# A change to a kernel

A Trainium2 kernel in Tile. Each change is traced through the code before it is run; then its result is given, and at the end why.

## The inputs

From the reference program:

~~~python
D_MODEL = 1024
BATCH = 1
SEQ = 1024
DEPTH = 2
CHUNK = 64
EPS = 1e-6
N_A = DEPTH // 2
N_B = DEPTH - N_A
A_CHUNK = 128
A_DFF = 2 * D_MODEL
A_GROUPS = 8
A_GROUP_DIM = A_DFF // A_GROUPS
B_HEADS = 16
B_HEAD_DIM = D_MODEL // B_HEADS
N_LEFT_CHUNKS = 8
BAND = (N_LEFT_CHUNKS + 1) * CHUNK
MAX_REL = 256
ATTN_SCALE = B_HEAD_DIM ** -0.5
NEG_INF = -1e30
FFN_HIDDEN = -(-8 * D_MODEL // (3 * 256)) * 256
kernel_name = "yoco_gmlp_chunked_relbias_attention_trunk"
_drawn_inputs = setup_inputs
def setup_inputs(seed: int = 0) -> dict:
    key = jax.random.key(seed)
    ks = jax.random.split(key, 18)
    return {
        "x": _normal(ks[0], (BATCH, SEQ, D_MODEL), 1.0),
        "a_norm": 1.0 + _normal(ks[1], (N_A, D_MODEL), 0.02),
        "a_w_in": _normal(ks[2], (N_A, D_MODEL, 2 * A_DFF), D_MODEL ** -0.5),
        "a_sgu_norm": 1.0 + _normal(ks[3], (N_A, A_DFF), 0.02),
        "a_w_spatial": _normal(ks[4], (N_A, A_GROUPS, A_CHUNK, A_CHUNK), A_CHUNK ** -0.5),
        "a_b_spatial": 1.0 + _normal(ks[5], (N_A, A_GROUPS, A_CHUNK), 0.1),
        "a_w_out": _normal(ks[6], (N_A, A_DFF, D_MODEL), A_DFF ** -0.5),
        "kv_norm": 1.0 + _normal(ks[7], (D_MODEL,), 0.02),
        "w_kv": _normal(ks[8], (D_MODEL, 2 * D_MODEL), D_MODEL ** -0.5),
        "b_norm": 1.0 + _normal(ks[9], (N_B, D_MODEL), 0.02),
        "b_w_q": _normal(ks[10], (N_B, D_MODEL, D_MODEL), D_MODEL ** -0.5),
        "b_rel_bias": _normal(ks[11], (N_B, B_HEADS, 2 * MAX_REL + 1), 0.1),
        "b_w_o": _normal(ks[12], (N_B, D_MODEL, D_MODEL), D_MODEL ** -0.5),
        "ffn_norm": 1.0 + _normal(ks[13], (DEPTH, D_MODEL), 0.02),
        "ffn_w_gate_up": _normal(ks[14], (DEPTH, D_MODEL, 2 * FFN_HIDDEN), D_MODEL ** -0.5),
        "ffn_w_down": _normal(ks[15], (DEPTH, FFN_HIDDEN, D_MODEL), FFN_HIDDEN ** -0.5),
        "final_norm": 1.0 + _normal(ks[16], (D_MODEL,), 0.02),
    }
def setup_inputs(seed=0):
    import zlib
    import numpy as np
    out = dict(_drawn_inputs(seed))
    spreads = {}
    factors = {'a_norm': 2.826,
     'a_sgu_norm': 6.062,
     'kv_norm': 8.0,
     'b_norm': 8.0,
     'b_rel_bias': 8.0,
     'ffn_norm': 3.338,
     'final_norm': 2.857}
    for name, (base, spread) in spreads.items():
        noise = np.random.default_rng([zlib.crc32(name.encode()), seed]).standard_normal(out[name].shape)
        drawn = base * np.exp(spread * noise) if base else spread * noise
        out[name] = __import__('jax').numpy.asarray(drawn.astype(out[name].dtype))
    for name, factor in factors.items():
        out[name] = (out[name] * factor).astype(out[name].dtype)
    return out
~~~

## The kernel

This version passes the check below. Parts that the changes do not touch are left out, as marked.

~~~python
from contextlib import ExitStack
import numpy as np
import concourse.bass as bass
import concourse.tile as tile
from concourse import mybir
from concourse.masks import make_identity
F32 = mybir.dt.float32
F32R = mybir.dt.float32r
I32 = mybir.dt.int32
AF = mybir.ActivationFunctionType
ALU = mybir.AluOpType
P = 128
D = 1024
S = 1024
KT = D // P
NTB = S // P
DFF_A = 2048
GA = 8
FF = 2816
FT = FF // P
NH = 16
HD = 64
NPAIR = NH // 2
WIN = 640
EPS = 1e-6
BIG = 3.0e38
MASK = 1.0e30
PBUFS = 4
FILL = 0.95
LAG = 2
HALF = (slice(0, 512), slice(512, 1024))
G_A, G_F0, G_F1, G_KV, G_B, G_FIN, G_SGU = 0, 8, 16, 24, 32, 40, 48
def _bc_mid(ap, n):
    return ap.rearrange("p (o c) -> p o c", o=1).broadcast_to([ap.shape[0], n, ap.shape[1]])
def _bc_last(ap, n):
    return ap.rearrange("p (c o) -> p c o", o=1).broadcast_to([ap.shape[0], ap.shape[1], n])
class Trunk:
    def __init__(self, tc, a, ctx):
        self.tc, self.nc, self.a, self.ctx = tc, tc.nc, a, ctx
        nc = self.nc
        cp = self.const = ctx.enter_context(tc.tile_pool(name="const", bufs=1))
        self.gv = cp.tile([P, 64], F32, name="gv")
        nc.sync.dma_start(self.gv, a["gv"])
        self.ident = cp.tile([P, P], F32, name="ident")
        make_identity(nc, self.ident)
        self.ones = cp.tile([P, P], F32, name="ones")
        nc.vector.memset(self.ones, 1.0)
        warm = cp.tile([P, 1], F32, name="warm")
        nc.scalar.activation(warm, self.ones[:, 0:1], AF.Gelu)
        self.rstdv = cp.tile([P, NTB], F32, name="rstdv")
        self.ss = cp.tile([P, NTB, 4], F32, name="ss")
        self.sst = cp.tile([P, NTB], F32, name="sst")
        for name in ("ms", "nt", "fr"):
            for _ in range(2):
                cp.tile([P, NTB], F32, name=name, bufs=2)
        cp.tile([P, NTB], F32, name="rstd")
        cp.tile([P, S], F32, name="rbc")
        cp.tile([P, 32], F32, name="pad")
        self.hp = ctx.enter_context(tc.tile_pool(name="h", bufs=1))
        self.wp = ctx.enter_context(tc.tile_pool(name="w", bufs=1))
# ... lines 61 to 63 left out
        self.NW = 4
    def pool(self, stack, name, bufs, psum=False, dram=False):
        kw = {}
        if psum:
            kw["space"] = bass.MemoryType.PSUM
        if dram:
            kw["space"] = bass.MemoryType.DRAM
        else:
            kw["reuse_waits"] = "tile"
        return stack.enter_context(self.tc.tile_pool(name=name, bufs=bufs, **kw))
    def prep_w(self, parts=1):
        nc = self.nc
        if self.wnext >= len(self.wlist):
            return
        src, gain = self.wlist[self.wnext]
        self.wnext += 1
        raw = self.wp.tile([P, 1024], F32, name="wraw", bufs=2)
        w = 1024 // parts
        for i in range(parts):
            nc.sync.dma_start(raw[:, i * w:(i + 1) * w], src[:, i * w:(i + 1) * w])
        if gain is not None:
            r3 = raw.rearrange("p (k c) -> p k c", k=KT)
            nc.gpsimd.tensor_tensor(r3, r3, _bc_last(self.gv[:, gain:gain + KT], P), ALU.mult)
        hi = self.wp.tile([P, 1024], F32R, name="whi", bufs=self.NW)
        lo = self.wp.tile([P, 1024], F32R, name="wlo", bufs=self.NW)
        for i in range(parts):
            c = slice(i * w, (i + 1) * w)
            self.split(hi[:, c], lo[:, c], raw[:, c])
        self.wq.append((hi, lo))
    def take_w(self):
        return self.wq.pop(0)
    def split(self, hi, lo, src):
        self.nc.scalar.copy(hi, src)
        self.nc.vector.tensor_tensor(lo, src, hi.bitcast(F32), ALU.subtract)
    def h_tiles(self, k):
        hi = self.hp.tile([P, S], F32R, name=f"hhi{k}")
        lo = self.hp.tile([P, S], F32R, name=f"hlo{k}")
        return hi, lo
    def scaled_split(self, x_t, k, gain):
        nc = self.nc
        hi, lo = self.h_tiles(k)
        if gain is None:
            self.split(hi, lo, x_t)
        else:
            g = self.gv[:, gain + k:gain + k + 1]
            nc.scalar.activation(hi, x_t, AF.Copy, scale=g)
            nc.vector.scalar_tensor_tensor(lo, x_t, g, hi.bitcast(F32), ALU.mult, ALU.subtract)
        return hi, lo
    def square_add(self, pool, acc, src, first, eng=None):
        nc = self.nc
        eng = eng or nc.gpsimd
        for o in range(0, src.shape[1], 512):
            w = min(512, src.shape[1] - o)
            c = slice(o, o + w)
            if first:
                nc.scalar.activation(acc[:, c], src[:, c], AF.Square)
            else:
                sq = pool.tile([P, w], F32, name="sq", bufs=2)
                nc.scalar.activation(sq, src[:, c], AF.Square)
                eng.tensor_tensor(acc[:, c], acc[:, c], sq, ALU.add)
    def square_back(self, pool, acc, src, first):
        nc = self.nc
        for c in HALF:
            sq = acc[:, c] if first else pool.tile([P, 512], F32, name="sq", bufs=2)
            nc.sync.dma_start(sq, src[:, c])
            nc.scalar.activation(sq, sq, AF.Square)
            if not first:
                nc.vector.tensor_tensor(acc[:, c], acc[:, c], sq, ALU.add)
    def rsqrt(self, pool, out, total, n):
        nc = self.nc
        w = out.shape[1]
        ms = self.const.tile([P, w], F32, name="ms", bufs=2)
        nc.vector.tensor_scalar(ms, total, 1.0 / n, EPS, ALU.mult, ALU.add)
        nc.vector.tensor_scalar(out.bitcast(I32), ms.bitcast(I32), -0.5, float(0x5F3759DF), ALU.mult, ALU.add)
        t = self.const.tile([P, w], F32, name="nt", bufs=2)
        for _ in range(3):
            nc.vector.tensor_tensor(t, ms, out, ALU.mult)
            nc.vector.scalar_tensor_tensor(t, t, -0.5, out, ALU.mult, ALU.mult)
            nc.vector.scalar_tensor_tensor(out, t, 1.5, out, ALU.add, ALU.mult)
    def stats(self, pool, st, acc, rstd):
        nc = self.nc
        w = acc.shape[1] // P
        for n in range(w):
            nc.tensor.matmul(st[:, n:n + 1], acc[:, n * P:(n + 1) * P], self.ones[:, 0:1], start=True, stop=True)
        self.rsqrt(pool, rstd, st[:, 0:w], D)
    def broadcast(self, pool, bc, rstd, out, tag=None):
        nc = self.nc
        w = rstd.shape[1]
        tag, bufs = tag or ("dg", 1)
        dg = pool.tile([P, w * P], F32, name="dg", tag=tag, bufs=bufs)
        nc.vector.tensor_tensor(
            dg.rearrange("p (n t) -> p n t", n=w), _bc_mid(self.ident, w), _bc_last(rstd, P), ALU.mult
        )
        nc.tensor.matmul(bc[:, 0:w * P], self.ones, dg, start=True, stop=True)
        if out is not None:
            nc.scalar.copy(out, bc[:, 0:w * P])
    def norm_input(self, pool, acc, x, gain):
        h = []
        for d in range(KT):
            h.append(self.scaled_split(x[d], d, gain))
        for d in range(KT):
            self.square_add(pool, acc, x[d], d == 0, self.nc.vector)
        return h
    def mm_cols(self, ps, w, h, kts=None):
        nc = self.nc
        whi, wlo = w
# ... lines 170 to 179 left out
    def mm_rows(self, psum, name, ws, ys, x, d, t):
        nc = self.nc
        last = len(ws) - 1
        ps = psum.tile([P, 512], F32, name=name)
        o = ps[:, 0:t.stop - t.start]
        c = slice(d * P, (d + 1) * P)
        for j, ((whi, wlo), (yhi, ylo)) in enumerate(zip(ws, ys)):
            for i, (wt, yt) in enumerate(((whi, yhi), (whi, ylo), (wlo, yhi))):
                nc.tensor.matmul(o, wt[:, c], yt[:, t], start=(j == 0 and i == 0), stop=(j == last and i == 2))
        nc.vector.tensor_tensor(x[d][:, t], x[d][:, t], o, ALU.add)
    def rows_all(self, psum, name, ws, ys, x):
        for d in range(KT):
            for s in range(2):
                self.mm_rows(psum, name, ws, ys, x, d, HALF[s])
    def run(self, stop=None):
# ... lines 195 to 211 left out
        with ExitStack() as xs:
            self.ps8 = self.pool(xs, "ps8", 8, psum=True)
            xp = self.pool(xs, "x", 1)
            x = [xp.tile([P, S], F32, name=f"x{d}") for d in range(KT)]
# ... lines 216 to 221 left out
            acc = self.const.tile([P, S], F32, name="rbc")
            h = self.norm_input(xp, acc, x, None)
            xr = self.pool(self.ctx, "xdram", 1, dram=True).tile([KT, P, S], F32, name="xr")
# ... lines 225 to 232 left out
    def dump(self, x):
        for d in range(KT):
            self.nc.sync.dma_start(self.a["out"][d], x[d])
    def mixer_a(self, x, xp):
        nc, a = self.nc, self.a
        with ExitStack() as st:
            dp = self.pool(st, "vdram", 1, dram=True)
            vd = dp.tile([GA, P, NTB, 256], F32, name="vd")
            cp = self.pool(st, "acst", 1)
            bbc = cp.tile([P, GA * P], F32, name="bbc")
            rstd = self.const.tile([P, NTB], F32, name="rstd")
            rstdv, ss = self.rstdv, self.ss
            psum = self.ps8
            wsr = cp.tile([P, GA, 2, P], F32R, name="wsr")
            acc = self.const.tile([P, S], F32, name="rbc")
            def bank():
                return psum.tile([P, 512], F32, name="ps")
            with ExitStack() as sv:
                tp = self.pool(sv, "avt", 1)
                ws = tp.tile([P, GA * P], F32, name="ws")
                h = [self.h_tiles(k) for k in range(KT)]
                def load_x(d, s):
                    t = HALF[s]
                    xt = x[d][:, t]
                    nc.scalar.dma_start(xt, a["xT"][d][:, t])
                    g = self.gv[:, G_A + d:G_A + d + 1]
                    hi, lo = h[d][0][:, t], h[d][1][:, t]
                    nc.scalar.activation(hi, xt, AF.Copy, scale=g)
                    nc.vector.scalar_tensor_tensor(lo, xt, g, hi.bitcast(F32), ALU.mult, ALU.subtract)
                    self.square_add(xp, acc[:, t], xt, d == 0)
# ... lines 263 to 270 left out
                for fb in range(4):
                    for half in range(2):
# ... lines 273 to 289 left out
                        for tt in range(4):
                            n = half * 4 + tt
                            vt = tp.tile([P, 512], F32, name="vt", bufs=4)
                            nc.scalar.activation(vt, ps[tt], AF.Gelu, scale=rstd[:, n:n + 1])
                            vsq = tp.tile([P, 512], F32, name="vsq", bufs=2)
# ... lines 295 to 298 left out
                        if fb == 0 and half == 1:
                            rbc = self.const.tile([P, S], F32, name="rbc")
# ... lines 301 to 310 left out
            with ExitStack() as su:
# ... lines 312 to 314 left out
                def prep_v(c, hf):
                    g, co = c // 2, (c % 2) * P
                    vr = up.tile([P, 4, P], F32, name="vr", bufs=2)
                    nc.sync.dma_start(vr, vd[g, :, hf * 4:hf * 4 + 4, co:co + P])
                    nc.vector.tensor_tensor(vr, vr, _bc_last(rstdv[:, hf * 4:hf * 4 + 4], P), ALU.mult)
                    vhi = up.tile([P, 4, P], F32R, name="vhi", bufs=2)
                    vlo = up.tile([P, 4, P], F32R, name="vlo", bufs=2)
                    self.split(vhi, vlo, vr)
                    vt[c, hf] = (vhi, vlo)
                def mix(c, n):
                    g, hf, m = c // 2, n // 4, n % 4
                    if n % 4 == 0:
                        pm["t"] = up.tile([P, 512], F32, name="mt", tag="t2", bufs=3)
# ... lines 328 to 344 left out
                    if hf == 0:
                        yt[c] = (yp.tile([P, S], F32R, name="yhi", bufs=3), yp.tile([P, S], F32R, name="ylo", bufs=3))
# ... lines 347 to 350 left out
                def do_u(c):
# ... lines 352 to 358 left out
                    u = up.tile([P, S], F32, name="u", bufs=2)
                    for s in range(2):
                        t = up.tile([P, 512], F32, name="ua", tag="t2", bufs=3)
# ... lines 362 to 383 left out
    def rows_late(self, psum, ws, ys, x, tok=HALF, done=None):
        nc = self.nc
        units = [(d, t) for t in tok for d in range(KT)] if done else [(d, t) for d in range(KT) for t in tok]
        for b in range(0, len(units), 8):
            us = units[b:b + 8]
            ps = [psum.tile([P, 512], F32, name="ps") for _ in us]
# ... lines 390 to 400 left out
    def ffn_slots(self, st, layer):
        hx = self.pool(st, f"hx{layer}", 1)
        hx.tile([P, 512], F32, name="pad")
        if layer == 0:
            tags = [(self.hp, f"hhi{i}") for i in range(8)] + [(self.hp, f"hlo{i}") for i in range(8)]
            tags += [(hx, f"hx_{i}") for i in range(12)]
        else:
            tags = [(hx, f"hx_{i}") for i in range(20)] + [(self.hp, f"hlo{i}") for i in range(8)]
        self.hx = hx
        self.slots = tags
    def slot(self, j, name, dtype=F32R):
        pool, tag = self.slots[j]
        return pool.tile([P, S], dtype, name=name, tag=tag)
    def scratch(self, name, dtype=F32):
        return self.hx.tile([P, S], dtype, name=name, tag="scr", bufs=3)
    def quad_load(self, layer, f):
        nc = self.nc
        raw = []
        for name in ("wg", "wup"):
            r = self.wp.tile([P, 1024], F32, name="wraw", bufs=2)
            nc.sync.dma_start(r, self.a[f"{name}{layer}"][f])
            raw.append(r)
        return {"raw": raw}
    def quad_places(self, q, keys):
        for k in keys:
            q[k] = (self.wp.tile([P, 1024], F32R, name="whi", bufs=self.NW),
                    self.wp.tile([P, 1024], F32R, name="wlo", bufs=self.NW))
    def quad_split(self, q, place, keys, src):
        hi, lo = q[place]
        w = src.shape[1]
        self.split(hi[:, 0:w], lo[:, 0:w], src)
        for i, k in enumerate(keys):
            q[k] = (hi[:, i * 512:(i + 1) * 512], lo[:, i * 512:(i + 1) * 512])
    def quad_sum12(self, q, s12):
        nc = self.nc
        g, u = q["raw"]
        q["s12"] = s12
        nc.gpsimd.tensor_tensor(s12[:, HALF[0]], u[:, HALF[0]], u[:, HALF[1]], ALU.add)
        nc.gpsimd.tensor_tensor(s12[:, HALF[1]], s12[:, HALF[0]], g[:, HALF[0]], ALU.subtract)
    def quad_sum34(self, q, s34):
        nc = self.nc
        g, u = q["raw"]
        q["s34"] = s34
        nc.gpsimd.tensor_tensor(s34[:, HALF[0]], g[:, HALF[0]], u[:, HALF[0]], ALU.subtract)
        nc.gpsimd.tensor_tensor(s34[:, HALF[1]], g[:, HALF[1]], q["s12"][:, HALF[1]], ALU.subtract)
    def quad_s12(self, q):
        if "s12" not in q:
            self.quad_sum12(q, self.scratch("s12"))
        self.quad_split(q, "S12", ("S1", "S2"), q["s12"])
    def quad_s34(self, q):
        if "s34" not in q:
            self.quad_sum34(q, self.scratch("s34"))
        self.quad_split(q, "S34", ("S3", "S4"), q["s34"])
    def quad_a(self, q):
        self.quad_split(q, "A", ("A11", "A12"), q["raw"][0])
    def quad_a22(self, q):
        self.quad_split(q, "AA", ("A22",), q["raw"][1][:, HALF[1]])
    QUAD = ("S12", "S34", "A", "AA")
    def down_load(self, layer, k):
        nc = self.nc
        src = self.a[f"wds{layer}"][k]
        r1 = self.wp.tile([P, 1024], F32, name="wraw", bufs=2)
        nc.sync.dma_start(r1, src)
        r2 = self.scratch(f"r2_{k}")
        nc.sync.dma_start(r2[:, 512:768], src[:, 768:1024])
        a11, a12, a21, a22 = (r1[:, c:c + 256] for c in (0, 256, 512, 768))
        TT = nc.gpsimd.tensor_tensor
        TT(r2[:, 0:256], a11, a21, ALU.subtract)
        TT(a21, a21, r2[:, 512:768], ALU.add)
        TT(a22, a21, a11, ALU.subtract)
        TT(r2[:, 256:512], a12, a22, ALU.subtract)
        return {"r1": r1, "r2": r2, "g": k // 4, "j": k % 4}
    def down_t1(self, q):
        hi = self.wp.tile([P, 1024], F32R, name="whi", bufs=self.NW)
        lo = self.wp.tile([P, 1024], F32R, name="wlo", bufs=self.NW)
        self.split(hi, lo, q.pop("r1"))
        for i, k in enumerate(("A11", "A12", "S1", "S2")):
            q[k] = (hi[:, i * 256:(i + 1) * 256], lo[:, i * 256:(i + 1) * 256])
    def down_t2(self, q):
        hi = self.wp.tile([P, 1024], F32R, name="whi", bufs=self.NW)
        lo = self.wp.tile([P, 1024], F32R, name="wlo", bufs=self.NW)
        self.split(hi[:, 0:768], lo[:, 0:768], q.pop("r2")[:, 0:768])
        for i, k in enumerate(("S3", "S4", "A22")):
            q[k] = (hi[:, i * 256:(i + 1) * 256], lo[:, i * 256:(i + 1) * 256])
    def b_plain(self, B, i, xe, xo, ge, go):
        nc = self.nc
        for (x_t, g, r, j) in ((xe, ge, 1, 0), (xo, go, 2, 8)):
            hi, lo = self.slot(j + i, f"b{r}h_{i}"), self.slot(j + 4 + i, f"b{r}l_{i}")
            nc.scalar.activation(hi, x_t, AF.Copy, scale=g)
            nc.vector.scalar_tensor_tensor(lo, x_t, g, hi.bitcast(F32), ALU.mult, ALU.subtract)
            for c in range(2):
                B[f"B{r}{c + 1}", i] = (hi[:, HALF[c]], lo[:, HALF[c]])
    def b_sums(self, B, i, xe, xo, ge, go):
        nc = self.nc
        t1, t2 = HALF
        e, t = self.scratch(f"e{i}"), self.scratch(f"t{i}")
        th, tl, t4 = (self.slot(j + i, f"b{k}_{i}") for k, j in (("th", 16), ("tl", 20), ("t4", 24)))
        stt = nc.vector.scalar_tensor_tensor
        nc.scalar.activation(e, xe, AF.Copy, scale=ge)
        nc.vector.tensor_tensor(t[:, t1], e[:, t2], e[:, t1], ALU.subtract)
        stt(t[:, t2], xo[:, t2], go, t[:, t1], ALU.mult, ALU.subtract)
        stt(e[:, t1], xo[:, t1], go, t[:, t2], ALU.mult, ALU.subtract)
        self.split(th, tl, t)
        self.split(t4[:, t1], t4[:, t2], e[:, t1])
        B["T1", i], B["T2", i] = ((th[:, c], tl[:, c]) for c in HALF)
        B["T4", i] = (t4[:, t1], t4[:, t2])
    def b_sum3(self, B, i, xe, xo, ge, go):
        nc = self.nc
        e = self.scratch(f"f{i}")[:, HALF[0]]
        nc.scalar.activation(e, xe[:, HALF[1]], AF.Copy, scale=ge)
        hi, lo = B["T3", i] = B["B12", i]
        nc.vector.scalar_tensor_tensor(e, xo[:, HALF[1]], go, e, ALU.mult, ALU.subtract)
        self.split(hi, lo, e)
    def product(self, ps, A, B, pairs, start, stop, goes_on=False):
        nc = self.nc
        (ahi, alo), key = A, B[0]
        for i in pairs:
            c = slice(i * P, (i + 1) * P)
            bhi, blo = B[1][key, i]
            for n, (w, h) in enumerate(((ahi, bhi), (ahi, blo), (alo, bhi))):
                nc.tensor.matmul(ps, w[:, c], h, start=(start and i == pairs[0] and n == 0),
                                 stop=(stop and i == pairs[-1] and n == 2), skip_group_check=goes_on)
    def ffn(self, x, layer, sqp):
        nc, a = self.nc, self.a
        with ExitStack() as st:
            psum = self.ps8 if layer == 0 else self.pool(st, "psF", 8, psum=True)
            dp = self.pool(st, f"fdram{layer}", 1, dram=True)
            xd = dp.tile([KT, P, S], F32, name="xd")
            yd = dp.tile([FT, P, S], F32, name="yd")
            td = dp.tile([(FT - 6) // 2, 7, P, S], F32, name="td")
            self.ffn_slots(st, layer)
            acc = self.const.tile([P, S], F32, name="rbc")
            rstd = self.const.tile([P, NTB], F32, name="rstd")
            gain = (G_F0, G_F1)[layer]
            xt = list(x)
            def xplace(d, name, dtype=F32):
                if layer == 0:
                    return sqp.tile([P, S], dtype, name=name, tag=f"x{d}")
                return self.hp.tile([P, S], dtype, name=name, tag=f"hhi{d}")
            def bank():
                return psum.tile([P, 512], F32, name="ps")
            gains = [self.gv[:, gain + d:gain + d + 1] for d in range(KT)]
            q0 = self.quad_load(layer, 0)
            self.quad_places(q0, ("G", "U"))
            self.quad_split(q0, "G", ("A11", "A12"), q0["raw"][0])
            self.quad_split(q0, "U", ("A21", "A22"), q0["raw"][1])
            q = self.quad_load(layer, 1)
            self.quad_sum12(q, self.slot(22, "s12_1", F32))
            self.quad_sum34(q, self.slot(23, "s34_1", F32))
            B = {}
            for i in range(4):
                for d in (2 * i, 2 * i + 1):
                    nc.sync.dma_start(xd[d], x[d])
                self.b_plain(B, i, x[2 * i], x[2 * i + 1], gains[2 * i], gains[2 * i + 1])
            add, mul, sub = ALU.add, ALU.mult, ALU.subtract
            TT = nc.vector.tensor_tensor
            t1, t2 = HALF
            def outs(f):
                places = (0, 1, 4 if f == 1 else 6, (3, 5, 7)[f % 3])
                return [xplace(j, f"{n}{f}") for j, n in zip(places, ("ac", "bu", "gg", "yy"))]
            ys = {}
            def y_parts(f):
                p = (f - 2) // 2
                ye, yo = ys.pop(f), ys.pop(f + 1)
                t = self.scratch(f"ty{f}")
                def out(n, y, place):
                    hi = xplace(place, f"yh{f}_{n}", F32R)
                    nc.scalar.copy(hi, y)
                    lo = y.bitcast(F32R)
                    TT(lo, y, hi.bitcast(F32), sub)
                    nc.sync.dma_start(td[p, 2 * n], hi.bitcast(F32))
                    nc.sync.dma_start(td[p, 2 * n + 1], y)
                def t12():
                    TT(t[:, t1], ye[:, t2], ye[:, t1], sub)
                    TT(t[:, t2], yo[:, t2], t[:, t1], sub)
                yield t12
                def t34():
                    TT(ye[:, t2], yo[:, t2], ye[:, t2], sub)
                    t4 = xplace(4, f"yt{f}", F32R)
                    r = t4[:, t2].bitcast(F32)
                    TT(r, yo[:, t1], t[:, t2], sub)
                    nc.scalar.copy(t4[:, t1], r)
                    TT(t4[:, t2], r, t4[:, t1].bitcast(F32), sub)
                    nc.sync.dma_start(td[p, 6], t4.bitcast(F32))
                yield t34
                yield lambda: out(1, yo, 2)
                yield lambda: out(0, ye, 4)
                yield lambda: out(2, t, 2)
            def gate(o, s, src):
                TT(o[2][:, HALF[s]], src, rbc[:, HALF[s]], mul)
                nc.scalar.activation(o[2][:, HALF[s]], o[2][:, HALF[s]], AF.Silu)
            def up(o, s, other, eng=None):
                y = o[3][:, HALF[s]]
                TT(y, y, rbc[:, HALF[s]], mul)
                TT(y, y, o[2][:, HALF[s]], mul)
            c11, c12, c21, c22 = (bank() for _ in range(4))
            self.quad_places(q, self.QUAD)
            def plain(m, banks):
                for i in range(4):
                    for r in "12":
                        for n, ps in enumerate(banks):
                            self.product(ps, q0[f"A{m}{r}"], (f"B{r}{n + 1}", B), [i],
                                         r == "1" and i == 0, r == "2" and i == 3)
            plain(1, (c11, c12))
            for i in range(4):
                self.b_sums(B, i, x[2 * i], x[2 * i + 1], gains[2 * i], gains[2 * i + 1])
                if i == 1:
                    self.quad_s12(q)
                    self.quad_s34(q)
            self.quad_a(q)
            o0 = [None, None, xplace(2, "gg0"), xplace(3, "yy0")]
            for s, ps in enumerate((c11, c12)):
                nc.scalar.copy(o0[2][:, HALF[s]], ps)
            plain(2, (c21, c22))
            for s, ps in enumerate((c21, c22)):
                nc.scalar.copy(o0[3][:, HALF[s]], ps)
            for i in range(4):
                self.b_sum3(B, i, x[2 * i], x[2 * i + 1], gains[2 * i], gains[2 * i + 1])
            self.quad_a22(q)
            def prod(ps, A, b, start=False, stop=True):
                self.product(ps, q[A], (b, B), range(4), start, stop, True)
            qn = self.quad_load(layer, 2)
            self.quad_places(qn, self.QUAD)
            pa, pd = bank(), bank()
            prod(pa, "A11", "B11", True)
            o = outs(1)
            ac, bu, gg, yy = o
            nc.scalar.copy(ac[:, t1], pa)
            prod(pd, "S4", "B22", True)
            prod(pa, "A12", "B21")
            nc.scalar.copy(gg[:, t1], pa)
            self.quad_s12(qn)
            pb, pc = bank(), bank()
            prod(pb, "S2", "T2", True)
            TT(bu[:, t1], pb, ac[:, t1], add)
            TT(gg[:, t2], pd, bu[:, t1], add)
            prod(pc, "S1", "T1", True)
            nc.scalar.copy(ac[:, t2], pc)
            TT(gg[:, t2], gg[:, t2], ac[:, t2], add)
            prod(pb, "S3", "T3")
            self.quad_a(qn)
            TT(bu[:, t2], pb, ac[:, t1], add)
            TT(yy[:, t2], bu[:, t2], ac[:, t2], add)
            self.quad_s34(qn)
            prod(pb, "A22", "T4")
            TT(yy[:, t1], pb, ac[:, t1], add)
            late = [o0, o]
            for d in range(KT):
                self.square_back(sqp or self.hx, acc, xd[d], d == 0)
            self.quad_a22(qn)
            q = qn
            wl = [(a[f"wd{layer}"][f], None) for f in (0, 1, FT - 4, FT - 3, FT - 2, FT - 1)]
            todo = []
            def some(n=1):
                for _ in range(n):
                    if todo:
                        todo.pop(0)()
            for f in range(2, FT):
                more = f + 1 < FT
                if more:
                    qn = self.quad_load(layer, f + 1)
                    self.quad_places(qn, self.QUAD)
                else:
                    self.wlist, self.wnext = wl + (self.att_w if layer == 0 else []), 0
                o = outs(f)
                ac, bu, gg, yy = o
                pa, pb, pc = bank(), bank(), bank()
                prod(pa, "A11", "B11", True)
                nc.scalar.copy(ac[:, t1], pa)
                prod(pb, "S2", "T2", True)
                TT(bu[:, t1], pb, ac[:, t1], add)
                some(2 + (f + 1) % 2)
                prod(pc, "S1", "T1", True)
                nc.scalar.copy(ac[:, t2], pc)
                self.quad_s12(qn) if more else self.prep_w()
                prod(pa, "A12", "B21")
                if f > 2:
                    gate(o, 0, pa)
                self.quad_a(qn) if more else self.prep_w()
                prod(pb, "S3", "T3")
                TT(bu[:, t2], pb, ac[:, t1], add)
                if f == 2:
                    bc = [bank(), bank()]
                    self.stats(None, bc[0], acc, rstd)
                    rbc = self.const.tile([P, S], F32, name="rbc")
                prod(pc, "S4", "B22", stop=True)
                if f == 2:
                    for s in range(2):
                        self.broadcast(self.hx, bc[s], rstd[:, 4 * s:4 * s + 4], rbc[:, HALF[s]], ("scr", 3))
                    for k in range(2):
                        _, _, g, y = late[k]
                        TT(g, g, rbc, mul)
                        nc.scalar.activation(g, g, AF.Silu)
                        TT(y, y, rbc, mul)
                        TT(y, y, g, mul)
                        nc.sync.dma_start(yd[k], y)
                    gate(o, 0, pa)
                TT(yy[:, t2], bu[:, t2], ac[:, t2], add)
                TT(gg[:, t2], pc, bu[:, t1], add)
                gate(o, 1, gg[:, t2])
                up(o, 1, None)
                if more:
                    self.quad_s34(qn)
                else:
                    d0 = self.down_load(layer, 0)
                    self.down_t1(d0)
                prod(pb, "A22", "T4", stop=True)
                TT(yy[:, t1], pb, ac[:, t1], add)
                up(o, 0, None)
                self.quad_a22(qn) if more else self.down_t2(d0)
                if f < FT - 4:
                    ys[f] = yy
                    if f % 2:
                        todo += y_parts(f - 1)
                else:
                    nc.sync.dma_start(yd[f], yy)
                q = qn
            yt = {}
            def load_y(f, j):
                r = self.slot(j, f"y{f}", F32)
                nc.sync.dma_start(r, yd[f])
                yt[f] = (self.slot(j + 1, f"y{f}h"), self.slot(j + 2, f"y{f}l"))
                self.split(*yt[f], r)
            load_y(0, 16)
            load_y(1, 19)
            x = [None] * KT
            order = (2, 4, 5, 7, 6, 0, 1, 3)
            for d in order:
# ... lines 729 to 731 left out
            T = {}
# ... lines 733 to 750 left out
            for d in order:
                for s in range(2):
                    self.mm_rows(psum, "ps", ws2, y2, x, d, HALF[s])
            def dprod(q, bank_, A, key, into, start=False, stop=False):
                ahi, alo = q[A]
                for i in range(2):
                    c = slice(i * P, (i + 1) * P)
                    bhi, blo = T[q["g"], key, i]
                    for n, (w, h) in enumerate(((ahi, bhi), (ahi, blo), (alo, bhi))):
                        nc.tensor.matmul(q[bank_], w[:, c], h, start=(start and i == 0 and n == 0),
                                         stop=(stop and i == 1 and n == 2), skip_group_check=True)
                for d, s in into:
                    o = x[q["j"] + 4 * d][:, HALF[s]]
                    TT(o, o, q[bank_], add)
# ... lines 765 to 833 left out
            def finish(t):
                w = t.stop - t.start
                nb = w // P
                fr = self.const.tile([P, nb], F32, name="fr", bufs=2)
# ... lines 838 to 865 left out
    def attention(self, h, acc, xr):
        nc, a = self.nc, self.a
        with ExitStack() as st:
            dp = self.pool(st, "odram", 1, dram=True)
            od = dp.tile([NPAIR, P, S], F32, name="od")
# ... lines 871 to 876 left out
            rstd = self.const.tile([P, NTB], F32, name="rstd")
            state = {}
            pp.tile([P, 32], F32, name="pad")
            def norm():
                t = ps_t.tile([P, 1024], F32, name="pt")
                self.stats(pp, t, acc, rstd)
                t = ps_t.tile([P, 1024], F32, name="pt")
                state["rbc"] = self.const.tile([P, S], F32, name="rbc")
                for s in range(2):
                    self.broadcast(pp, t[:, HALF[s]], rstd[:, 4 * s:4 * s + 4], state["rbc"][:, HALF[s]],
                                   ("p", PBUFS))
            def proj_steps(p):
                cur = {}
                for kind in "vkq":
                    for kt in range(KT):
                        def step(kind=kind, kt=kt):
                            if kt == 0:
                                if p == 0 and kind == "k":
                                    t = ps_s.tile([P, 2, 512], F32, name="s")
                                    cur["ps"] = [t[:, 0, :], t[:, 1, :]]
                                else:
                                    cur["ps"] = [ps_pj.tile([P, 512], F32, name="pj") for _ in range(2)]
# ... lines 899 to 910 left out
            def finish(p, kind, ps):
                f = kq.tile([P, S], F32, name="pf", bufs=1)
# ... lines 913 to 919 left out
                if kind == "q":
                    for j in range(2):
                        r, o = slice(64 * j, 64 * j + 64), slice(64 - 64 * j, 128 - 64 * j)
                        q = kq.tile([P, S], F32R, name="qd", bufs=3)
                        qlo = kq.tile([P, S], F32R, name="qlo", bufs=3)
# ... lines 925 to 930 left out
                elif kind == "k":
                    for j in range(2):
                        r, o = slice(64 * j, 64 * j + 64), slice(64 - 64 * j, 128 - 64 * j)
                        k = kq.tile([P, S], F32R, name="kd", bufs=3)
# ... lines 935 to 937 left out
                else:
                    vt = kq.tile([P, NTB, 2, P], F32R, name="vt", bufs=2)
                    tp = ps_t.tile([P, 1024], F32, name="pt")
# ... lines 941 to 948 left out
            def load_bias(hd):
                nb = pp.tile([P, WIN], F32, name="nb", bufs=2)
                nc.sync.dma_start(nb, a["bias"][hd])
                nc.scalar.mul(nb, nb, -1.0)
                state["b", hd] = nb
            def scores(p, j, b):
# ... lines 955 to 959 left out
                ps = ps_s.tile([P, 2, 512], F32, name="s")
# ... lines 961 to 968 left out
                pt = pp.tile([P, WIN], F32, name="p", bufs=PBUFS)
                mn = pp.tile([P, 1], F32, name="mn", bufs=4)
# ... lines 971 to 975 left out
                sm = pp.tile([P, 1], F32, name="sm", bufs=4)
                nc.scalar.activation(pt[:, 0:nc_], pt[:, 0:nc_], AF.Exp, bias=mn, scale=-1.0, accum_out=sm)
                rc = pp.tile([P, 1], F32, name="rc", bufs=4)
# ... lines 979 to 981 left out
            def transposes(p, j, b):
                nk = min(b + 1, 5)
                pt = state.pop(("p", p, j, b))
                tp = ps_t.tile([P, 1024], F32, name="pt")
                for i in range(nk):
                    nc.tensor.transpose(tp[:, i * P:(i + 1) * P], pt[:, i * P:(i + 1) * P], self.ident)
                if b % 2 == 0:
                    state["t", p, j, b // 2] = (
                        pp.tile([P, 2 * WIN], F32R, name="thi", bufs=2), pp.tile([P, 2 * WIN], F32R, name="tlo", bufs=2))
                thi, tlo = state["t", p, j, b // 2]
                o = (b % 2) * WIN
                self.split(thi[:, o:o + nk * P], tlo[:, o:o + nk * P], tp[:, 0:nk * P])
            def values(p, j, u):
# ... lines 995 to 998 left out
                po = ps_o.tile([P, 256], F32, name="po")
# ... lines 1000 to 1013 left out
                lo = pp.tile([64, 256], F32, name="olo", bufs=2)
# ... lines 1015 to 1017 left out
            def att_steps(p):
# ... lines 1019 to 1021 left out
                def start():
                    state[p, "o"] = kq.tile([P, S], F32, name="o", bufs=1)
                    load_bias(2 * p)
                    load_bias(2 * p + 1)
# ... lines 1026 to 1034 left out
                def end():
                    nc.sync.dma_start(od[p], state.pop((p, "o")))
# ... lines 1037 to 1039 left out
            def reload():
                for d in range(KT):
                    x.append(self.hp.tile([P, S], F32, name=f"xb{d}", tag=f"hhi{d}"))
                    nc.sync.dma_start(x[d], xr[d])
            def out_steps(t):
                cur = {}
                def load():
                    cur["ys"] = []
                    for q in range(2):
                        o = kq.tile([P, S], F32, name="pf", bufs=1)
                        nc.sync.dma_start(o, od[t + q])
                        i = (2 * (t + q)) % 8
                        yhi = self.hp.tile([P, S], F32R, name=f"o{t + q}h", tag=f"hlo{i}")
                        ylo = self.hp.tile([P, S], F32R, name=f"o{t + q}l", tag=f"hlo{i + 1}")
                        self.split(yhi, ylo, o)
                        cur["ys"].append((yhi, ylo))
                    cur["ws"] = [self.take_w(), self.take_w()]
# ... lines 1057 to 1062 left out
                def end():
                    self.prep_w()
                    self.prep_w()
# ... lines 1066 to 1089 left out
    def cols(w):
        m = w.shape[1] // P
        return np.ascontiguousarray(w.reshape(KT, P, m, P).transpose(2, 1, 0, 3)).reshape(m, P, KT * P)
    def cols2(w):
        w = cols(w)
        k = w.reshape(w.shape[0], P, KT // 2, 2, P).transpose(0, 1, 3, 2, 4)
        return np.ascontiguousarray(k).reshape(w.shape)
    def rows(w):
        return np.ascontiguousarray(w).reshape(w.shape[0] // P, P, D)
# ... lines 1099 to 1129 left out
_OUT = (KT, P, S)
def kernel(**inputs):
    import concourse.bacc as _bacc
    from concourse.bass_utils import run_bass_kernel_spmd as _run
    nc = _bacc.Bacc("TRN2", target_bir_lowering=False, num_devices=1)
    arrays = prepare(inputs)
    a = {k: nc.dram_tensor(k, v.shape, mybir.dt.from_np(v.dtype), kind="ExternalInput").ap() for k, v in arrays.items()}
    a["out"] = nc.dram_tensor("out", _OUT, F32, kind="ExternalOutput").ap()
    with tile.TileContext(nc) as tc, ExitStack() as ctx:
        Trunk(tc, a, ctx).run()
    r = _run(nc, [arrays], core_ids=[0])
    got = r.results[0]["out"].reshape(D, S)
    return np.ascontiguousarray(got.T).reshape(1, S, D)
~~~

## The check

Each version is built for the chip and then run in the instruction-level simulator with its race detector on. The run must end, and the outputs must be finite and agree with the reference within bounds. A version can fail by a data race, a semaphore race, a deadlock, NaN or inf, wrong values, a read of memory that it has not written, or a refusal by the build. The simulator fills memory that was never written with NaN and refuses most reads of bytes that still belong to an earlier tile. Tile gives a tile its slot at its first write; tiles of one tag take their slots in the order in which the code first writes them, while other ready work may be reordered; a deadlock over slots is found when the kernel is built.

## Change 1, to the kernel above

~~~diff
--- before.py
+++ after.py
@@ -61,7 +61,7 @@
         self.wlist = []
         self.wnext = 0
         self.wq = []
-        self.NW = 4
+        self.wi = 0
     def pool(self, stack, name, bufs, psum=False, dram=False):
         kw = {}
         if psum:
@@ -84,12 +84,18 @@
         if gain is not None:
             r3 = raw.rearrange("p (k c) -> p k c", k=KT)
             nc.gpsimd.tensor_tensor(r3, r3, _bc_last(self.gv[:, gain:gain + KT], P), ALU.mult)
-        hi = self.wp.tile([P, 1024], F32R, name="whi", bufs=self.NW)
-        lo = self.wp.tile([P, 1024], F32R, name="wlo", bufs=self.NW)
+        hi, lo = self.w_next()
         for i in range(parts):
             c = slice(i * w, (i + 1) * w)
             self.split(hi[:, c], lo[:, c], raw[:, c])
         self.wq.append((hi, lo))
+    def w_place(self, i):
+        i %= 4
+        return (self.wp.tile([P, 1024], F32R, name="whi", tag=f"whi{i}"),
+                self.wp.tile([P, 1024], F32R, name="wlo", tag=f"wlo{i}"))
+    def w_next(self):
+        self.wi += 1
+        return self.w_place(self.wi - 1)
     def take_w(self):
         return self.wq.pop(0)
     def split(self, hi, lo, src):
@@ -421,10 +427,12 @@
             nc.sync.dma_start(r, self.a[f"{name}{layer}"][f])
             raw.append(r)
         return {"raw": raw}
-    def quad_places(self, q, keys):
-        for k in keys:
-            q[k] = (self.wp.tile([P, 1024], F32R, name="whi", bufs=self.NW),
-                    self.wp.tile([P, 1024], F32R, name="wlo", bufs=self.NW))
+    PLACES = {"S12": 2, "S34": 0, "A": 3}
+    def quad_places(self, q, f):
+        for k, i in self.PLACES.items():
+            q[k] = self.w_place(self.wi + i - 2)
+        c = HALF[f % 2]
+        q["AA"] = tuple(t[:, c] for t in self.aa)
     def quad_split(self, q, place, keys, src):
         hi, lo = q[place]
         w = src.shape[1]
@@ -455,7 +463,6 @@
         self.quad_split(q, "A", ("A11", "A12"), q["raw"][0])
     def quad_a22(self, q):
         self.quad_split(q, "AA", ("A22",), q["raw"][1][:, HALF[1]])
-    QUAD = ("S12", "S34", "A", "AA")
     def down_load(self, layer, k):
         nc = self.nc
         src = self.a[f"wds{layer}"][k]
@@ -471,14 +478,12 @@
         TT(r2[:, 256:512], a12, a22, ALU.subtract)
         return {"r1": r1, "r2": r2, "g": k // 4, "j": k % 4}
     def down_t1(self, q):
-        hi = self.wp.tile([P, 1024], F32R, name="whi", bufs=self.NW)
-        lo = self.wp.tile([P, 1024], F32R, name="wlo", bufs=self.NW)
+        hi, lo = self.w_next()
         self.split(hi, lo, q.pop("r1"))
         for i, k in enumerate(("A11", "A12", "S1", "S2")):
             q[k] = (hi[:, i * 256:(i + 1) * 256], lo[:, i * 256:(i + 1) * 256])
     def down_t2(self, q):
-        hi = self.wp.tile([P, 1024], F32R, name="whi", bufs=self.NW)
-        lo = self.wp.tile([P, 1024], F32R, name="wlo", bufs=self.NW)
+        hi, lo = self.w_next()
         self.split(hi[:, 0:768], lo[:, 0:768], q.pop("r2")[:, 0:768])
         for i, k in enumerate(("S3", "S4", "A22")):
             q[k] = (hi[:, i * 256:(i + 1) * 256], lo[:, i * 256:(i + 1) * 256])
@@ -541,7 +546,7 @@
                 return psum.tile([P, 512], F32, name="ps")
             gains = [self.gv[:, gain + d:gain + d + 1] for d in range(KT)]
             q0 = self.quad_load(layer, 0)
-            self.quad_places(q0, ("G", "U"))
+            q0["G"], q0["U"] = self.w_next(), self.w_next()
             self.quad_split(q0, "G", ("A11", "A12"), q0["raw"][0])
             self.quad_split(q0, "U", ("A21", "A22"), q0["raw"][1])
             q = self.quad_load(layer, 1)
@@ -594,7 +599,6 @@
                 TT(y, y, rbc[:, HALF[s]], mul)
                 TT(y, y, o[2][:, HALF[s]], mul)
             c11, c12, c21, c22 = (bank() for _ in range(4))
-            self.quad_places(q, self.QUAD)
             def plain(m, banks):
                 for i in range(4):
                     for r in "12":
@@ -605,9 +609,11 @@
             for i in range(4):
                 self.b_sums(B, i, x[2 * i], x[2 * i + 1], gains[2 * i], gains[2 * i + 1])
                 if i == 1:
+                    for k, j in self.PLACES.items():
+                        q[k] = self.w_place(self.wi + j - 2)
                     self.quad_s12(q)
-                    self.quad_s34(q)
-            self.quad_a(q)
+                    self.quad_a(q)
+            self.quad_s34(q)
             o0 = [None, None, xplace(2, "gg0"), xplace(3, "yy0")]
             for s, ps in enumerate((c11, c12)):
                 nc.scalar.copy(o0[2][:, HALF[s]], ps)
@@ -616,38 +622,54 @@
                 nc.scalar.copy(o0[3][:, HALF[s]], ps)
             for i in range(4):
                 self.b_sum3(B, i, x[2 * i], x[2 * i + 1], gains[2 * i], gains[2 * i + 1])
+            self.aa = self.w_place(self.wi + 1 - 2)
+            q["AA"] = tuple(t[:, t2] for t in self.aa)
             self.quad_a22(q)
-            def prod(ps, A, b, start=False, stop=True):
+            def prod(q, ps, A, b, start=False, stop=False):
                 self.product(ps, q[A], (b, B), range(4), start, stop, True)
+            def last(f, q, o, ps):
+                gg, yy = o[2:]
+                prod(q, ps, "A22", "T4", stop=True)
+                y = yy[:, t1]
+                if f == 1:
+                    nc.scalar.copy(y, ps)
+                    return
+                TT(y, ps, rbc[:, t1], mul)
+                TT(y, y, gg[:, t1], mul)
+                if f < FT - 4:
+                    ys[f] = yy
+                    if f % 2:
+                        todo.extend(y_parts(f - 1))
+                else:
+                    nc.sync.dma_start(yd[f], yy)
             qn = self.quad_load(layer, 2)
-            self.quad_places(qn, self.QUAD)
-            pa, pd = bank(), bank()
-            prod(pa, "A11", "B11", True)
+            self.quad_places(qn, 2)
+            pb, pd = bank(), bank()
+            prod(q, pb, "A11", "B11", True)
             o = outs(1)
             ac, bu, gg, yy = o
-            nc.scalar.copy(ac[:, t1], pa)
-            prod(pd, "S4", "B22", True)
-            prod(pa, "A12", "B21")
-            nc.scalar.copy(gg[:, t1], pa)
+            nc.scalar.copy(ac[:, t1], pb)
+            prod(q, pd, "S4", "B22", True, True)
+            pa = bank()
+            prod(q, pa, "A12", "B21", True, True)
+            TT(gg[:, t1], pa, ac[:, t1], add)
             self.quad_s12(qn)
-            pb, pc = bank(), bank()
-            prod(pb, "S2", "T2", True)
-            TT(bu[:, t1], pb, ac[:, t1], add)
+            prod(q, pb, "S2", "T2")
+            nc.scalar.copy(bu[:, t1], pb)
             TT(gg[:, t2], pd, bu[:, t1], add)
-            prod(pc, "S1", "T1", True)
+            pc = bank()
+            prod(q, pc, "S1", "T1", True, True)
             nc.scalar.copy(ac[:, t2], pc)
             TT(gg[:, t2], gg[:, t2], ac[:, t2], add)
-            prod(pb, "S3", "T3")
             self.quad_a(qn)
-            TT(bu[:, t2], pb, ac[:, t1], add)
-            TT(yy[:, t2], bu[:, t2], ac[:, t2], add)
+            prod(q, pb, "S3", "T3")
+            TT(yy[:, t2], pb, ac[:, t2], add)
             self.quad_s34(qn)
-            prod(pb, "A22", "T4")
-            TT(yy[:, t1], pb, ac[:, t1], add)
             late = [o0, o]
             for d in range(KT):
                 self.square_back(sqp or self.hx, acc, xd[d], d == 0)
             self.quad_a22(qn)
+            before = (1, q, o, pb)
             q = qn
             wl = [(a[f"wd{layer}"][f], None) for f in (0, 1, FT - 4, FT - 3, FT - 2, FT - 1)]
             todo = []
@@ -655,65 +677,82 @@
                 for _ in range(n):
                     if todo:
                         todo.pop(0)()
+            def normed(k):
+                _, _, g, y = late[k]
+                TT(g, g, rbc, mul)
+                nc.scalar.activation(g, g, AF.Silu)
+                TT(y, y, rbc, mul)
+                TT(y, y, g, mul)
+                nc.sync.dma_start(yd[k], y)
             for f in range(2, FT):
                 more = f + 1 < FT
                 if more:
                     qn = self.quad_load(layer, f + 1)
-                    self.quad_places(qn, self.QUAD)
+                    self.quad_places(qn, f + 1)
                 else:
                     self.wlist, self.wnext = wl + (self.att_w if layer == 0 else []), 0
                 o = outs(f)
                 ac, bu, gg, yy = o
                 pa, pb, pc = bank(), bank(), bank()
-                prod(pa, "A11", "B11", True)
-                nc.scalar.copy(ac[:, t1], pa)
-                prod(pb, "S2", "T2", True)
-                TT(bu[:, t1], pb, ac[:, t1], add)
+                prod(q, pb, "A11", "B11", True)
+                nc.scalar.copy(ac[:, t1], pb)
+                prod(q, pc, "S1", "T1", True)
+                nc.scalar.copy(ac[:, t2], pc)
+                last(*before)
+                if f == 3:
+                    normed(1)
                 some(2 + (f + 1) % 2)
-                prod(pc, "S1", "T1", True)
-                nc.scalar.copy(ac[:, t2], pc)
+                prod(q, pb, "S2", "T2")
+                nc.scalar.copy(bu[:, t1], pb)
                 self.quad_s12(qn) if more else self.prep_w()
-                prod(pa, "A12", "B21")
-                if f > 2:
-                    gate(o, 0, pa)
-                self.quad_a(qn) if more else self.prep_w()
-                prod(pb, "S3", "T3")
-                TT(bu[:, t2], pb, ac[:, t1], add)
+                def p2():
+                    prod(q, pa, "A12", "B21", True, True)
+                    TT(gg[:, t1], pa, ac[:, t1], add)
+                def p3():
+                    prod(q, pc, "S4", "B22", stop=True)
+                    TT(gg[:, t2], pc, bu[:, t1], add)
+                def p7():
+                    prod(q, pb, "S3", "T3")
+                    TT(yy[:, t2], pb, ac[:, t2], add)
                 if f == 2:
+                    p3()
+                    self.quad_a22(qn)
+                    p2()
                     bc = [bank(), bank()]
                     self.stats(None, bc[0], acc, rstd)
                     rbc = self.const.tile([P, S], F32, name="rbc")
-                prod(pc, "S4", "B22", stop=True)
-                if f == 2:
+                    self.quad_a(qn)
+                    p7()
                     for s in range(2):
                         self.broadcast(self.hx, bc[s], rstd[:, 4 * s:4 * s + 4], rbc[:, HALF[s]], ("scr", 3))
-                    for k in range(2):
-                        _, _, g, y = late[k]
-                        TT(g, g, rbc, mul)
-                        nc.scalar.activation(g, g, AF.Silu)
-                        TT(y, y, rbc, mul)
-                        TT(y, y, g, mul)
-                        nc.sync.dma_start(yd[k], y)
-                    gate(o, 0, pa)
-                TT(yy[:, t2], bu[:, t2], ac[:, t2], add)
-                TT(gg[:, t2], pc, bu[:, t1], add)
-                gate(o, 1, gg[:, t2])
-                up(o, 1, None)
-                if more:
+                    gate(o, 1, gg[:, t2])
+                    gate(o, 0, gg[:, t1])
+                    up(o, 1, None)
+                    normed(0)
+                    self.quad_s34(qn)
+                elif more:
+                    p3()
+                    gate(o, 1, gg[:, t2])
+                    self.quad_a22(qn)
+                    p2()
+                    gate(o, 0, gg[:, t1])
+                    self.quad_a(qn)
+                    p7()
+                    up(o, 1, None)
                     self.quad_s34(qn)
                 else:
+                    p2()
+                    gate(o, 0, gg[:, t1])
+                    self.prep_w()
+                    p7()
                     d0 = self.down_load(layer, 0)
                     self.down_t1(d0)
-                prod(pb, "A22", "T4", stop=True)
-                TT(yy[:, t1], pb, ac[:, t1], add)
-                up(o, 0, None)
-                self.quad_a22(qn) if more else self.down_t2(d0)
-                if f < FT - 4:
-                    ys[f] = yy
-                    if f % 2:
-                        todo += y_parts(f - 1)
-                else:
-                    nc.sync.dma_start(yd[f], yy)
+                    p3()
+                    gate(o, 1, gg[:, t2])
+                    up(o, 1, None)
+                    last(f, q, o, pb)
+                    self.down_t2(d0)
+                before = (f, q, o, pb)
                 q = qn
             yt = {}
             def load_y(f, j):
~~~

### Trace

1. Hunks in order.
   - `__init__`: `NW` goes, `self.wi = 0` arrives.
   - `prep_w`, `down_t1`, `down_t2`, q0: these use `w_next()`, with tags `whi0..3`/`wlo0..3`, one buffer each.
   - `quad_places`: S12, S34 and A come from `w_place`. `AA` becomes a half of one lasting tile `self.aa`.
   - f=1: `quad_a` moves into `i == 1`, `quad_s34` goes after the loop, and pb now starts with A11·B11.
   - Main loop: products are reordered, A22 is deferred into `last(*before)`, and `normed(1)` moves to f=3.
   - f=21: `down_t1` precedes `p3`, and `last` is called inside the iteration.

2. Slots. Let w be `wi` before q0. G takes w and U takes w+1, leaving `wi` = w+2.
   - S12 is w+2, S34 is w, A is w+3 and aa is w+1 (mod 4). S34 therefore follows G, and aa follows U.
   - G is last read in `plain(1)`, and S34 is first written later by `quad_s34(q)`.
   - U is last read in `plain(2)`, and aa is first written afterwards by `quad_a22(q)`. Both are in order.
   - Space is unchanged: four hi and four lo tiles of 4 KiB per partition, as before.

3. Is any steady-state slot overwritten too early? Take f=10.
   - S1 and S2 are read before `self.quad_s12(qn)`.
   - A11 is read at the top and A12 in `p2()`, before `self.quad_a(qn)`.
   - S4 (`p3`) and S3 (`p7`) come before `self.quad_s34(qn)`. The f=2 branch keeps the same relations.
   - `tile()` is called early, but a slot is taken only at the first write, so those early calls are harmless.

4. aa halves: f=1 uses HALF[1], f=2 HALF[0], f=3 HALF[1].
   - In iteration 2, `last(*before)` reads f=1's A22 from HALF[1]. `quad_a22(qn)` for f=3 then overwrites that half.
   - In iteration 21, f=20's A22 (HALF[0]) is read first. f=21's own (HALF[1]) is read in `last(f, q, o, pb)`.
   - Each write after a read falls within one tile, so Tile orders it.

5. Slot inversion at f=1? `s34_1` sits in `slot(22+1)`, and `b_sums` for i=3 takes `slot(20+3)` for `tl`, the same tag. `quad_s34(q)` now reads `s34_1` after that `tl` write in code order.
   - `tl` must wait until `s34_1` is released, hence until the S34 split.
   - That split needs `s34_1` (filled on GpSimd before) and slot w, which is freed by `plain(1)`.
   - `plain(1)` needs only q0 and the `b_plain` tiles. Nothing in that chain waits for `tl` of i=3.
   - Other ready work may pass a blocked write, so this is a delay with no cycle.
   - The unchanged code has the same shape: `o0[2]` takes tag x2 before `b_sum3` reads `x[2]`.

6. Inversion at f=21. The first `prep_w` takes w+2 (S12, read by then), and the second takes w+3 (A, after `p2`). `down_t1` takes w+4 = w, the S34 slot, while `p3()` still reads S4 and stands after it.
   - Does `p3` wait for `down_t1`? It needs pc, whose copy to `ac[:, t2]` is earlier, plus the old S34 tile and B22. It opens no new tile.
   - `TT(gg[:, t2], pc, bu[:, t1], add)` needs bu, also earlier. So `p3` can run, release S34 and let `down_t1` write.
   - `down_t1` reads r1, whose `wraw` slot is freed by the first `prep_w` split. No cycle appears.
   - Because Tile's release waits for all accessors, S4 cannot be clobbered.
   - `down_t2` takes w+5 = w+1 (aa), after `last` has read A22.

7. Arithmetic.
   - Old yy t1 was P1+S2T2+S3T3+A22T4, with P1 added from ac. Now P1 starts pb and stays there.
   - bu t1 = P1+S2T2, and yy t2 = pb+ac t2 = P1+S2T2+S3T3+S1T1, as before.
   - gg t1 = A12B21+ac t1.
   - gg t2 in the loop is pc (S1T1+S4B22)+bu t1. At f=1 it is pd+bu t1, then ac t2 is added. All agree with the old values.

8. PSUM. pb starts with `start=True` in its own bank, and later products accumulate there. Partial sums are now read without `stop`. The Trainium skill's PSUM page states that last_mm has no observable effect and that a synchronised read of a partial sum inside a group is allowed. `skip_group_check` is passed, and Tile serializes same-bank pairs of two engines.
   - First writes run c11, c12, c21, c22, pb1, pd1, pa1, pc1: eight banks. Iteration 2 then writes pb2, pc2, pa2, bc0, bc1 while pb1 lives until `last(*before)`. At most six of that iteration's banks are live, and the c banks are freed by the o0 copies, which wait for `b_sum3`, itself behind `plain(2)`. No bank cycle forms.

9. Lifetimes into the next iteration. gg (place 6) of f is read in `last` before gg of f+1 is first written in `p3`/`p2`.
   - yy places cycle 3, 5, 7. yy2 (place 7) gets its t1 in iteration 3, is consumed by out(0) in iteration 5, and yy5 is written after that by `p7`.
   - `normed(1)` in iteration 3 uses gg1 (place 4) and yy1 (place 5). Place 4 is next used by yt in iteration 4, and place 5 by yy4.
   - `normed(0)` in iteration 2 precedes yy3 in place 3.

10. Unwritten reads? `last` for f=1 returns before touching `rbc`. For f=2 it runs in iteration 3, after both broadcasts. `gate(o, 0, ...)` has finished gg t1 before `last` multiplies by it, in every branch. `todo.extend` runs before `some`, so f=3's five parts go three in iteration 4 and two in iteration 5. f=17's finish in 19.

11. Operands: `TT(y, ps, rbc[:, t1], mul)` has one PSUM input on VectorE, which is legal. GpSimd gains no PSUM operand. `scr` at f=2 holds s12, dg, dg, then s34, the old order.

12. `w_next` fixes a ring where any free slot served before. Lines 729-865, `proj_steps` and `out_steps` are partly left out, so later orders of `prep_w` against `down_t1` cannot be checked. The printed start fits: wd0, wd1, d0, d0, with `mm_rows` on `ws2` before `dprod`.

13. Weighing. The riskiest access is `down_t1` writing the S34 slot ahead of `p3`. It closes because `prod(q, pc, "S4", "B22", stop=True)` depends on nothing that `down_t1` produces. The s34_1/`tl` inversion closes likewise. Should one of these fail after all, a deadlock at build would come first. The forecast is a pass.

Verdict before the run: it passes the check (chance of passing: 75 in 100).

### Result

The version passed the check. It also gave the right result on a Trainium2 chip.

## Why change 1 passed

A near version read memory that it had not written, or went out of bounds:

~~~text
RuntimeError: Attempt to read data for sbuf tensor gg21_7516 (id: 884) accessed memory that's potentially conflicting with
  - gg20_7396 (line 543, 
~~~

From that version to this one:

~~~diff
--- before.py
+++ after.py
@@ -748,7 +748,7 @@
                     d0 = self.down_load(layer, 0)
                     self.down_t1(d0)
-                    up(o, 1, None)
                     p3()
                     gate(o, 1, gg[:, t2])
+                    up(o, 1, None)
                     last(f, q, o, pb)
                     self.down_t2(d0)
~~~

The place that could most easily break is the last trip, f=21. `outs(f)` puts `gg` at place 6 for every f above 1, so `gg21` takes the bytes of `gg20`. The slot passes over at the first write, which in the last branch is `TT(gg[:, t1], pa, ac[:, t1], add)` in `p2()`. That fills only the t1 half. The t2 half is written only by `TT(gg[:, t2], pc, bu[:, t1], add)` in `p3()`, then by `gate(o, 1, gg[:, t2])`.

`up(o, 1, None)` reads that half in `TT(y, y, o[2][:, HALF[s]], mul)`. Here it stands after `p3()` and the gate, so the bytes are those of `gg21`.

The near version differs only in calling `up(o, 1, None)` before `p3()`. Its message names a read of `gg21_7516` over bytes of `gg20_7396`. The message does not name the reading instruction, but the moved call is the only difference, and that multiply is the one read of `gg` in `up`. The deciding rule, a refused read of bytes still belonging to an earlier tile, is the checker's, and the message shows it.

The kernel before the change kept the same order, with `gate(o, 1, gg[:, t2])` ahead of `up(o, 1, None)`.

The trace in hindsight. The forecast was right. No step, however, checked the order the near version breaks: step 10 verified that the gate on `gg` t1 precedes `last`, but not that `p3()` and `gate(o, 1, ...)` precede `up(o, 1, None)` for t2 at f=21. Step 13 instead ranked `down_t1` against `p3` as the riskiest access. The outcome was therefore reached without the closest risk being closed. The result settles the slot-inversion doubts of steps 5 and 6: the build found no deadlock. Step 12 left open the order of later `prep_w` and `down_t1` calls in lines left out; the pass shows that it works, without showing how.

To carry over. When products are reordered in one branch of a loop over a single-slot tile that is written in halves, check in each branch, the last trip included, that every half is written before its consumer reads it; a first write to the other half has already taken over the old tile's bytes.
